# A change to a kernel

A Trainium2 kernel in Tile for eight cores. Each change is traced through the code before it is run; then its result is given, and at the end why.

## The inputs

From the reference program:

~~~python
D_MODEL = 1024
BATCH = 1
SEQ = 512
DEPTH = 2
GRID_W = 64
CTX_LEN = 256
N_MIXERS = 2
N_POOL_GROUPS = 4
POOL_WINDOWS = (2, 4, 8, 16)
POOL_GROUP_DIM = D_MODEL // N_POOL_GROUPS
HEAD_DIM = 128
N_Q_HEADS = D_MODEL // HEAD_DIM
N_KV_HEADS = 2
Q_PER_KV = N_Q_HEADS // N_KV_HEADS
QKV_DIM = (N_Q_HEADS + 2 * N_KV_HEADS) * HEAD_DIM
ROPE_THETA = 10000.0
Q_BLOCK = 128
D_FF = 4 * D_MODEL
N_MOD = 6
EPS = 1e-6
N_POOL_LAYERS = (DEPTH + 1) // 2
N_ATTN_LAYERS = DEPTH // 2
kernel_name = 'hybrid_pool_attn_dit_block'
_drawn_inputs = setup_float32
def setup_float32(seed: int = 0) -> dict:
    key = jax.random.key(0)
    ks = jax.random.split(key, 20)
    f32 = jnp.float32
    nrm = lambda k, shape: jax.random.normal(k, shape, f32)
    gain = lambda k, shape: 1.0 + 0.05 * nrm(k, shape)
    return {
        'x': nrm(ks[0], (BATCH, SEQ, D_MODEL)),
        'c': nrm(ks[1], (BATCH, D_MODEL)),
        'ctx': nrm(ks[2], (BATCH, CTX_LEN, D_MODEL)),
        'c_ctx': nrm(ks[3], (D_MODEL,)),
        'w_ada': nrm(ks[4], (DEPTH, D_MODEL, N_MOD * D_MODEL)) * (0.5 * D_MODEL ** -0.5),
        'b_ada': 0.01 * nrm(ks[5], (DEPTH, N_MOD * D_MODEL)),
        'g_mix_pre': gain(ks[6], (DEPTH, D_MODEL)),
        'g_mix_post': gain(ks[7], (DEPTH, D_MODEL)),
        'g_mlp_pre': gain(ks[8], (DEPTH, D_MODEL)),
        'g_mlp_post': gain(ks[9], (DEPTH, D_MODEL)),
        'w_pool': nrm(ks[10], (N_POOL_LAYERS, N_POOL_GROUPS, POOL_GROUP_DIM, POOL_GROUP_DIM)) * POOL_GROUP_DIM ** -0.5,
        'pool_scale': 1.0 + 0.1 * nrm(ks[11], (N_POOL_LAYERS, D_MODEL)),
        'w_qkv': nrm(ks[12], (N_ATTN_LAYERS, D_MODEL, QKV_DIM)) * D_MODEL ** -0.5,
        'g_q': gain(ks[13], (N_ATTN_LAYERS, HEAD_DIM)),
        'g_k': gain(ks[14], (N_ATTN_LAYERS, HEAD_DIM)),
        'w_o': nrm(ks[15], (N_ATTN_LAYERS, D_MODEL, D_MODEL)) * D_MODEL ** -0.5,
        'w_mlp_in': nrm(ks[16], (DEPTH, D_MODEL, D_FF)) * D_MODEL ** -0.5,
        'w_mlp_out': nrm(ks[17], (DEPTH, D_FF, D_MODEL)) * D_FF ** -0.5,
    }
def setup_float32(seed=0):
    import zlib
    import numpy as np
    out = dict(_drawn_inputs(seed))
    spreads = {}
    factors = {'g_mix_pre': 3.306, 'g_mix_post': 2.891, 'g_mlp_post': 2.846, 'g_q': 8.0, 'g_k': 8.0}
    for name, (base, spread) in spreads.items():
        noise = np.random.default_rng([zlib.crc32(name.encode()), seed]).standard_normal(out[name].shape)
        drawn = base * np.exp(spread * noise) if base else spread * noise
        out[name] = __import__('jax').numpy.asarray(drawn.astype(out[name].dtype))
    for name, factor in factors.items():
        out[name] = (out[name] * factor).astype(out[name].dtype)
    return out
def setup_inputs():
    return {k: jnp.asarray(v).astype(jnp.bfloat16) for k, v in setup_float32(0).items()}
~~~

## The kernel

This version passes the check below.

~~~python
import numpy as np
import concourse.bass as bass
from concourse import mybir
N = 8
SLOTS = 15
BULK = 3
GRID_W = 64
WINDOWS = (2, 4, 8, 16)
def input_shard_spec():
    return {"w_ada": (None, None, ("core_a", "core_b", "hbm"))}
def _window_starts(p):
    return min(max(64 * p - 8, 0), 432), min(max(32 * p - 8, 0), 208)
def _pool_tables():
    t = np.zeros((N, 128, 480), np.float32)
    for p in range(N):
        for (start, rows, base, L, own, n, col) in (
            (_window_starts(p)[0], 80, 0, 512, 64 * p, 64, 0),
            (_window_starts(p)[1], 48, 80, 256, 32 * p, 32, 64),
        ):
            for i in range(n):
                tok = own + i
                for g, w in enumerate(WINDOWS):
                    lo, hi = max(tok - w // 2, 0), min(tok + w - w // 2, L)
                    for s in range(lo, hi):
                        t[p, base + s - start, g * 96 + col + i] += 1.0 / (hi - lo)
                    t[p, base + tok - start, g * 96 + col + i] -= 1.0
                t[p, base + tok - start, 384 + col + i] = 1.0
    return t.astype(np.float16)
def _rope_tables():
    t = np.zeros((N, 128, 128), np.float32)
    inv = (10000.0 ** (-np.arange(0, 64, 2, dtype=np.float64) / 64))
    for p in range(N):
        tok = 64 * p + np.arange(64)
        row, col = tok // GRID_W, tok % GRID_W
        for d in range(128):
            ang = (row if d < 64 else col) * inv[d % 32]
            t[p, d, :64] = np.cos(ang)
            t[p, d, 64:] = np.sin(ang)
    return t
def _rotation():
    t = np.zeros((128, 128), np.float16)
    for d in range(128):
        if d % 64 < 32:
            t[d + 32, d] = -1.0
        else:
            t[d - 32, d] = 1.0
    return t
class _Order:
    def __init__(self, idle):
        self.now, self.at, self.tasks, self.idle = 0.0, {}, [], idle
    def add(self, prio, gen, ready=0.0):
        self.tasks.append([prio, gen, ready])
    def later(self, delay, fn):
        def once():
            fn()
            return
            yield
        self.tasks.append([-1, once(), self.now + delay])
    def event(self, key, delay):
        self.at[key] = self.now + delay
    def run(self):
        while self.tasks:
            when = lambda t: t[2] if isinstance(t[2], float) else self.at.get(t[2], 1e9)
            ready = [t for t in self.tasks if when(t) <= self.now]
            if ready:
                t = min(ready, key=lambda t: t[0])
            else:
                t = min(self.tasks, key=lambda t: (when(t), t[0]))
                assert when(t) < 1e9, [t[2] for t in self.tasks]
                self.idle(when(t) - self.now)
                self.now = when(t)
            try:
                got = next(t[1])
                t[2] = got if isinstance(got, tuple) else self.now + float(got)
            except StopIteration:
                self.tasks.remove(t)
def kernel(tc, ins, outs):
    nc = tc.nc
    bf, f16, f32 = mybir.dt.bfloat16, mybir.dt.float16, mybir.dt.float32
    A, Op, X = mybir.ActivationFunctionType, mybir.AluOpType, mybir.AxisListType.X
    out = outs[0]
    SCALE = 128.0 ** -0.5
    n = 32
    pool_tab = nc.inline_tensor(_pool_tables(), name="pool_tab")
    rope_tab = nc.inline_tensor(_rope_tables(), name="rope_tab")
    rot_tab = nc.inline_tensor(_rotation(), name="rot_tab")
    with (
        tc.sbuf_pool(name="one", bufs=1) as one,
        tc.sbuf_pool(name="wts", bufs=1) as wts,
        tc.sbuf_pool(name="work", bufs=1) as work,
        tc.psum_pool(name="psum", bufs=1) as psum,
    ):
        def ps(tag, shape, dt=f32):
            return psum.tile(shape, dt, name=tag, tag=tag, bufs={"big": 3, "mid": 2, "acc": 2, "sml": 1}[tag])
        def wk(tag, shape, dt, bufs):
            return work.tile(shape, dt, name=tag, tag=tag, bufs=bufs)
        def idle(gap):
            count = int((gap - 0.4) / 0.09)
            if count > 0:
                t = ps("sml", [128, 128])
                for _ in range(count):
                    nc.tensor.matmul(t[:], lhsT=ones[:], rhs=neg[:], start=True, stop=True)
        order = _Order(idle)
        def mm(o, lhsT, rhs, start, stop):
            cols = 1
            for d in rhs.shape[1:]:
                cols *= d
            order.now += max(0.026, cols * 0.000513)
            nc.tensor.matmul(o, lhsT=lhsT, rhs=rhs, start=start, stop=stop)
        nc.scalar.preload_act_table_set("natural_log_exp_and_others")
        pid_sp = nc.sync.partition_id()
        e0, e7 = (7 - pid_sp) // 7, pid_sp // 7
        why = "the core index is in range(8): e0 and e7 clamp the window at both ends"
        lat0 = nc.s_assert_within(pid_sp * 64 - 8 + e0 * 8 - e7 * 8, 0, 432, skip_runtime_bounds_check_because=why)
        ctx0 = nc.s_assert_within(pid_sp * 32 - 8 + e0 * 8 - e7 * 8, 0, 208, skip_runtime_bounds_check_because=why)
        cv = one.tile([16, 128], bf, name="cv")
        nc.sync.dma_start(out=cv[0:8, :], in_=ins["c"][0].rearrange("(a b) -> a b", b=128))
        nc.scalar.dma_start(out=cv[8:16, :], in_=ins["c_ctx"][:].rearrange("(a b) -> a b", b=128))
        idb = one.tile([128, 128], bf, name="idb")
        nc.gpsimd.memset(idb[:], 1.0)
        nc.gpsimd.affine_select(out=idb[:], in_=idb[:], compare_op=Op.is_equal, fill=0.0, base=0, pattern=[[-1, 128]], channel_multiplier=1)
        bulk = []
        def load(dst, src, limit=True):
            d = nc.sync.dma_start(out=dst, in_=src)
            if limit and len(bulk) >= BULK:
                tc.add_manual_dep(d.ins, bulk[-BULK].ins.name, mybir.DependencyInfo(mybir.DependencyClass.Sync, mybir.DependencyReason.DATA), reason="queue depth")
            bulk.append(d)
        def slot(shape):
            return wts.tile(shape, bf, name="slot", tag="slot", bufs=SLOTS)
        def rows(src, parts, width):
            per = 2048 // width
            ts = []
            for k in range(0, parts, per):
                t = slot([128, per, width])
                for h in range(0, per, per // 2):
                    load(t[:, h : h + per // 2], src(k + h, per // 2).rearrange("(k p) f -> p k f", p=128))
                ts.append(t)
            return lambda k: ts[k // per][:, k % per]
        def load_ada(i, limit):
            ts = []
            for k in (0, 2, 4, 6):
                t = wts.tile([128, 2, 768], bf, name="ada", tag="ada", bufs=4)
                load(t[:], ins["w_ada"][i, k * 128 : (k + 2) * 128, :].rearrange("(k p) f -> p k f", p=128), limit)
                ts.append(t)
            return ts
        ada0 = load_ada(0, False)
        xs = one.tile([128, 1024], bf, name="xs")
        nc.sync.dma_start(out=xs[0:80, :], in_=ins["x"][0, bass.ds(lat0, 80), :])
        nc.sync.dma_start(out=xs[80:128, :], in_=ins["ctx"][0, bass.ds(ctx0, 48), :])
        pid_act = nc.scalar.partition_id()
        v1 = one.tile([96, 128], bf, name="v1")
        nc.scalar.dma_start(out=v1[:], in_=ins["b_ada"][:, :].rearrange("l (a b) -> (l a) b", b=128))
        ptab = one.tile([128, 5, 96], f16, name="ptab")
        nc.scalar.dma_start(out=ptab[:], in_=pool_tab[bass.ds(pid_act, 1), :, :].rearrange("o p (g t) -> (o p) g t", g=5))
        v2 = one.tile([74, 128], bf, name="v2")
        for j, nm in enumerate(("g_mix_pre", "g_mix_post", "g_mlp_pre", "g_mlp_post")):
            nc.gpsimd.dma_start(out=v2[16 * j : 16 * j + 16, :], in_=ins[nm][:, :].rearrange("l (a b) -> (l a) b", b=128))
        nc.gpsimd.dma_start(out=v2[64:72, :], in_=ins["pool_scale"][:, :].rearrange("l (a b) -> (l a) b", b=128))
        nc.gpsimd.dma_start(out=v2[72:73, :], in_=ins["g_q"][:, :])
        nc.gpsimd.dma_start(out=v2[73:74, :], in_=ins["g_k"][:, :])
        rope = one.tile([128, 2, 64], f32, name="rope")
        nc.scalar.dma_start(out=rope[:], in_=rope_tab[bass.ds(pid_act, 1), :, :].rearrange("o p (a f) -> (o p) a f", a=2))
        rot = one.tile([128, 128], f16, name="rot")
        nc.scalar.dma_start(out=rot[:], in_=rot_tab[:, :])
        wpool = slot([128, 4, 2, 256])
        for g in (0, 2):
            load(wpool[:, g : g + 2], ins["w_pool"][0, g : g + 2].rearrange("g (k p) e -> p g k e", p=128))
        win, wout = [None, None], [None, None]
        def load_in(i):
            win[i] = rows(lambda k, m: ins["w_mlp_in"][i, k * 128 : (k + m) * 128, bass.ds(pid_sp * 512, 512)], 8, 512)
        def load_out(i):
            wout[i] = rows(lambda k, m: ins["w_mlp_out"][i, bass.ds(pid_sp * 512 + k * 128, m * 128), :], 4, 1024)
        load_in(0)
        ada1 = load_ada(1, True)
        load_out(0)
        wkv = rows(lambda k, m: ins["w_qkv"][0, k * 128 : (k + m) * 128, 1024:1536], 8, 512)
        wq = rows(lambda k, m: ins["w_qkv"][0, k * 128 : (k + m) * 128, 0:1024], 8, 1024)
        wo = rows(lambda k, m: ins["w_o"][0, k * 128 : (k + m) * 128, :], 8, 1024)
        load_in(1)
        load_out(1)
        ones = one.tile([128, 128], bf, name="ones")
        nc.vector.memset(ones[:], 1.0)
        neg = one.tile([128, 128], bf, name="neg")
        nc.vector.memset(neg[:], -1.0)
        eps = one.tile([128, 1], f32, name="eps")
        nc.vector.memset(eps[:], 1e-6)
        U3, U2 = (0, 1, 2), (0, 1)
        CH = {0: ((0, 4), (4, 8)), 1: ((0, 8),), 2: ((0, 8),)}
        mods_all = [one.tile([128, 8, 12], f32, name=f"mods_all{i}") for i in range(2)]
        mods_own = [one.tile([128, 12], f32, name=f"mods_own{i}") for i in range(2)]
        h_all = [{u: [one.tile([128, 8, (b - a) * n], f16, name=f"h_all{i}{u}{a}") for a, b in CH[u]] for u in us} for i, us in ((0, U3), (1, U2))]
        p_all = [{u: [one.tile([128, 8, 2 * n], bf, name=f"p_all{i}{u}{j}") for j in range(4)] for u in us} for i, us in ((0, U3), (1, U2))]
        k_all = [one.tile([128, 2, 8, n], f16, name=f"k_all{u}") for u in U3]
        v_all = [one.tile([128, 2, 8, n], bf, name=f"v_all{u}") for u in U3]
        o_all = [one.tile([128, 8, 256], bf, name=f"o_all{u}") for u in U2]
        shared = [*mods_all, *k_all, *v_all, *o_all]
        for i in range(2):
            for u in h_all[i]:
                shared += h_all[i][u] + p_all[i][u]
        with tc.collective(replica_groups=[list(range(N))], shared_outs=[t[:] for t in shared], sems=48) as cc:
            sems = iter(cc.sems)
            def gather(dst, src, pattern="R p f -> S p R f"):
                s = next(sems)
                return s, cc.remote_dma_broadcast_einops(dst, src, remote_sem=s, repeat=pattern), dst
            def alltoall(dst, src):
                s = next(sems)
                return s, cc.remote_dma_broadcast_einops(dst, src, remote_sem=s, rearrange="R p S f -> S p R f"), dst
            def arrive(t):
                cc.wait_inc(t[0], t[1], acquire=[t[2]])
            def ada_mods(i, w):
                mp = ps("sml", [128, 6, 2, 2])
                for k in range(8):
                    for j in range(6):
                        mm(mp[:, j], w[k // 2][:, k % 2, j * 128 : (j + 1) * 128], sil[:, k], k == 0 and j == 0, k == 7 and j == 5)
                nc.vector.tensor_reduce(mods_own[i][:], mp[:].rearrange("p j c h -> p (j c) h"), axis=X, op=Op.add)
                return gather(mods_all[i][:], mods_own[i][:])
            with tc.manual_schedule(engines={mybir.EngineType.PE, mybir.EngineType.DVE}):
                cT_ps = ps("mid", [128, 16], bf)
                nc.tensor.transpose(cT_ps[:], cv[:], idb[0:16, 0:16])
                cT = one.tile([128, 16], f32, name="cT")
                nc.vector.tensor_copy(cT[:], cT_ps[:])
                sg = one.tile([128, 16], f32, name="sg")
                nc.scalar.activation(sg[:], cT[:], A.Exp, scale=-1.0)
                nc.vector.tensor_scalar_add(sg[:], sg[:], 1.0)
                nc.vector.reciprocal(sg[:], sg[:])
                nc.vector.tensor_tensor(sg[:], sg[:], cT[:], op=Op.mult)
                sil = one.tile([128, 8, 2, 2], bf, name="sil")
                sgv = sg[:].rearrange("p (c k) -> p k c", c=2)
                nc.vector.tensor_copy(sil[:, :, :, 0], sgv)
                nc.vector.tensor_tensor(sil[:, :, :, 1], sgv, sil[:, :, :, 0], op=Op.subtract)
                b_ps = ps("mid", [128, 96], bf)
                nc.tensor.transpose(b_ps[:], v1[:], idb[0:96, 0:96])
                bT = one.tile([128, 2, 48], f32, name="bT")
                nc.vector.tensor_copy(bT[:], b_ps[:].rearrange("p (l j) -> p l j", l=2))
                for j in (1, 4):
                    nc.vector.tensor_scalar_add(bT[:, :, 8 * j : 8 * j + 8], bT[:, :, 8 * j : 8 * j + 8], 1.0)
                mx_ = {0: ada_mods(0, ada0)}
                g_ps = ps("mid", [128, 74], bf)
                nc.tensor.transpose(g_ps[:], v2[:], idb[0:74, 0:74])
                gT = one.tile([128, 74], f32, name="gT")
                nc.vector.tensor_copy(gT[:], g_ps[:])
                junk = one.tile([128, 1024], bf, name="junk")
                ss = one.tile([128, 1], f32, name="ss")
                sp = one.tile([128, 2], f32, name="sp")
                nc.scalar.activation(junk[:, 0:576], xs[:, 0:576], A.Square, accum_out=sp[:, 0:1])
                nc.vector.scalar_tensor_tensor(out=junk[:, 576:], in0=xs[:, 576:], scalar=1.0, in1=xs[:, 576:], op0=Op.mult, op1=Op.mult, accum_out=sp[:, 1:2])
                nc.vector.tensor_tensor(ss[:], sp[:, 0:1], sp[:, 1:2], op=Op.add)
                nc.scalar.activation(ss[:], ss[:], A.Ln, scale=1.0 / 1024, bias=eps[:])
                nc.scalar.activation(ss[:], ss[:], A.Exp, scale=-0.5)
                nc.vector.tensor_scalar(out=ptab[:, 0:4, :], in0=ptab[:, 0:4, :], scalar1=ss[:], scalar2=None, op0=Op.mult)
                idle(2.1)
                pd = []
                for u in U3:
                    t = ps("big", [128, 8, 2, n])
                    for c in range(8):
                        g = c // 2
                        mm(t[:, c], xs[:, c * 128 : (c + 1) * 128], ptab[:, g : 5 : 4 - g, n * u : n * u + n], True, True)
                    pd.append(t)
                psq = one.tile([128, 8, 128], bf, name="psq")
                ps2 = one.tile([128, 8], f32, name="ps2")
                nc.vector.tensor_tensor(ps2[:], gT[:, 64:72], gT[:, 64:72], op=Op.mult)
                nc.gpsimd.tensor_copy(psq[:], ps2[:].unsqueeze(2).to_broadcast([128, 8, 128]))
            mv = {}
            def gv(j, i):
                return gT[:, 16 * j + 8 * i : 16 * j + 8 * i + 8].unsqueeze(2).to_broadcast([128, 8, 2])
            def mod_vectors(i):
                arrive(mx_[i])
                mall = mods_all[i][:].rearrange("p r (j c) -> p (r j) c", c=2)
                v = {nm: one.tile([128, 8, 2], f32, name=f"{nm}_{i}") for nm in ("a1", "g1", "a2", "g2")}
                def plus(o, j, k=1):
                    nc.vector.tensor_tensor(o, mall[:, 8 * j : 8 * (j + k)], bT[:, i, 8 * j : 8 * (j + k)].unsqueeze(2).to_broadcast([128, 8 * k, 2]), op=Op.add)
                def times(nm, j):
                    nc.vector.tensor_tensor(v[nm][:], v[nm][:], gv(j, i), op=Op.mult)
                mv[i] = v
                plus(v["a1"][:], 1)
                times("a1", 0)
                yield
                plus(v["g1"][:], 2)
                times("g1", 1)
                if i == 0:
                    nc.vector.tensor_tensor(v["g1"][:], v["g1"][:], gT[:, 64:72].unsqueeze(2).to_broadcast([128, 8, 2]), op=Op.mult)
                plus(v["a2"][:], 4)
                times("a2", 2)
                v["s2"] = one.tile([128, 8, 2], f16, name=f"s2_{i}")
                plus(v["s2"][:], 3)
                plus(v["g2"][:], 5)
                times("g2", 3)
                if i == 1:
                    v["s1"] = one.tile([128, 8, 2], f32, name="s1_1")
                    plus(v["s1"][:], 0)
                    v["S1"] = one.tile([128, 2, 8, n], f16, name="S1")
                    for c in range(2):
                        nc.vector.tensor_copy(v["S1"][:, c], v["s1"][:, :, c].unsqueeze(2).to_broadcast([128, 8, n]))
            def col(v, u):
                return v[:, :, u // 2].unsqueeze(2).to_broadcast([128, 8, n])
            def stats(sq, lhsT=None):
                t = ps("sml", [128, n])
                for c in range(8):
                    mm(t[:], ones[:] if lhsT is None else lhsT[:, c], sq[:, c, :], c == 0, c == 7)
                r = wk("r", [128, n], f32, 3)
                nc.scalar.activation(r[:], t[:], A.Ln, scale=1.0 / 1024, bias=eps[:])
                nc.scalar.activation(r[:], r[:], A.Exp, scale=-0.5)
                return r[:].unsqueeze(1).to_broadcast([128, 8, n])
            def norm(src, g, u, lhsT=None):
                sq = wk("sq", [128, 8, n], bf, 3)
                nc.scalar.activation(sq[:], src, A.Square)
                z = wk("z", [128, 8, n], f32, 4)
                nc.vector.tensor_tensor(z[:], src, col(g, u), op=Op.mult)
                yield 0.65
                r = stats(sq, lhsT)
                return z, r
            def post_norm(u, y, g, xin, xout, lhsT=None):
                z, r = yield from norm(y, g, u, lhsT)
                nc.vector.tensor_tensor(z[:], z[:], r, op=Op.mult)
                nc.vector.tensor_tensor(xout, z[:], xin, op=Op.add)
            x1 = [one.tile([128, 8, n], f32, name=f"x1{u}") for u in U3]
            x2 = [one.tile([128, 8, n], f32, name=f"x2{u}") for u in U3]
            x3 = [one.tile([128, 8, n], f32, name=f"x3{u}") for u in U2]
            hx, px, kx, vx = {}, {}, {}, {}
            def mlp_input(i, u, x):
                z, r = yield from norm(x, mv[i]["a2"], u)
                hx[i, u] = []
                for (a, b), dst in zip(CH[u], h_all[i][u]):
                    h = wk(f"h{b - a}", [128, (b - a) * n], f16, 3)
                    nc.vector.tensor_tensor(h[:].rearrange("p (c t) -> p c t", t=n), z[:, a:b], r[:, a:b], op=Op.mult)
                    def send(dst=dst, h=h, b=b):
                        hx[i, u].append(gather(dst[:], h[:]))
                        if b == 8:
                            order.event(("h", i, u), 2.4 if u == 0 else 3.0)
                    order.later(1.0 + 0.025 * b, send)
            def start(u):
                dT = wk("dT", [128, 8, n], f16, 3)
                nc.vector.tensor_tensor(dT[:], pd[u][:, :, 0], col(mv[0]["a1"], u), op=Op.mult)
                yield 0.45
                y = ps("mid" if u else "acc", [128, 8, n])
                for c in range(8):
                    g, e = c // 2, c % 2
                    for k in range(2):
                        mm(y[:, c], wpool[:, g, k, e * 128 : (e + 1) * 128], dT[:, 2 * g + k], k == 0, k == 1)
                yield from post_norm(u, y[:], mv[0]["g1"], pd[u][:, :, 1], x1[u][:], psq)
                yield 1.7
                yield from mlp_input(0, u, x1[u][:])
            bias = [one.tile([128, 4, 2], f32, name=f"bias{i}") for i in range(2)]
            def shift_bias(i):
                t = ps("sml", [128, 4, 2])
                for f in range(4):
                    for k in range(8):
                        mm(t[:, f], win[i](k)[:, f * 128 : (f + 1) * 128], mv[i]["s2"][:, k], k == 0, k == 7)
                nc.vector.tensor_copy(bias[i][:], t[:])
                yield 0.0
            def mlp(i, u):
                yield ("h", i, u)
                banks = [ps("big", [128, k, 8 * n]) for k in (2, 1, 1)]
                up = [banks[0][:, 0], banks[0][:, 1], banks[1][:, 0], banks[2][:, 0]]
                act = wk("act", [128, 4, 8 * n], bf, 2)
                def evac(f):
                    r = wk("relu", [128, 8 * n], f16, 3)
                    nc.scalar.activation(r[:], up[f], A.Relu, bias=bias[i][:, f, u // 2 : u // 2 + 1])
                    nc.vector.tensor_tensor(act[:, f], r[:], r[:], op=Op.mult)
                pieces = list(zip(CH[u], h_all[i][u], hx[i, u]))
                for j, ((a, b), t, x) in enumerate(pieces):
                    arrive(x)
                    hv = t[:].rearrange("p r (c t) -> p r c t", t=n)
                    for f in range(4):
                        for k in range(a, b):
                            mm(up[f].rearrange("p (r t) -> p r t", t=n), win[i](k)[:, f * 128 : (f + 1) * 128], hv[:, :, k - a, :],
                               k == 0 and f != 1, k == 7 and f != 0)
                        if b == 8 and f > 0:
                            for e in (0, 1) if f == 1 else (f,):
                                evac(e)
                        yield 0.0
                px[i, u] = []
                for j in range(4):
                    po = wk("po", [128, 8, 2, n], bf, 5)
                    dn = ps("mid", [128, 2, 8 * n])
                    for f in range(4):
                        for c in range(2):
                            mm(dn[:, c], wout[i](f)[:, (2 * j + c) * 128 : (2 * j + c + 1) * 128], act[:, f], f == 0 and c == 0, f == 3 and c == 1)
                    pov, dnv = po[:].rearrange("p r c t -> p c r t"), dn[:].rearrange("p c (r t) -> p c r t", t=n)
                    if j % 2 == 0:
                        nc.scalar.copy(pov, dnv)
                    else:
                        nc.vector.tensor_copy(pov, dnv)
                    def send(j=j, po=po):
                        px[i, u].append(alltoall(p_all[i][u][j][:], po[:].rearrange("p r c t -> p r (c t)")))
                        if j == 3:
                            order.event(("p", i, u), 2.3)
                            order.event(("sent", i, u), 0.0)
                    order.later(0.85, send)
                    yield 0.0
            def sum_parts(i, u):
                yield ("p", i, u)
                m = ps("acc", [128, 8, n])
                for j in range(4):
                    arrive(px[i, u][j])
                    for r in range(8):
                        mm(m[:, 2 * j : 2 * j + 2].rearrange("p c t -> p (c t)"), idb[:], p_all[i][u][j][:, r, :], r == 0, r == 7)
                return m
            gcos = one.tile([128, 2, 64], f32, name="gcos")
            rq = one.tile([128, 2, 128], f16, name="rq")
            def head_consts():
                for j in range(2):
                    nc.vector.tensor_scalar(out=rq[:, j], in0=rot[:], scalar1=gT[:, 72 + j : 73 + j], scalar2=None, op0=Op.mult)
                    nc.vector.tensor_scalar(out=gcos[:, j], in0=rope[:, 0], scalar1=gT[:, 72 + j : 73 + j], scalar2=None, op0=Op.mult)
                yield 0.0
            def head_norm(src, heads):
                w = heads * n
                sq = wk("sq", [128, 256], bf, 3)[:, 0:w]
                nc.scalar.activation(sq, src, A.Square)
                yield 0.45 if heads == 2 else 0.65
                t = ps("mid", [128, w])
                mm(t[:], ones[:], sq, True, True)
                r = wk("hr", [128, 256], f32, 2)[:, 0:w]
                nc.scalar.activation(r, t[:], A.Ln, scale=1.0 / 128, bias=eps[:])
                nc.scalar.activation(r, r, A.Exp, scale=-0.5)
                qn = wk("qn", [128, 256], f16, 2)[:, 0:w]
                nc.vector.tensor_tensor(qn, src, r, op=Op.mult)
                return qn
            def rotate(qn, heads, j, u, out_t):
                w = heads * n
                rp = ps("mid", [128, w])
                mm(rp[:], rq[:, j], qn, True, True)
                sl = slice(n * u, n * u + n)
                t1 = wk("t1", [128, 256], f32, 2)[:, 0:w].rearrange("p (h t) -> p h t", t=n)
                nc.vector.tensor_tensor(t1, qn.rearrange("p (h t) -> p h t", t=n), gcos[:, j, sl].unsqueeze(1).to_broadcast([128, heads, n]), op=Op.mult)
                t2 = wk("t2", [128, 256], f32, 2)[:, 0:w].rearrange("p (h t) -> p h t", t=n)
                nc.vector.tensor_tensor(t2, rp[:].rearrange("p (h t) -> p h t", t=n), rope[:, 1, sl].unsqueeze(1).to_broadcast([128, heads, n]), op=Op.mult)
                nc.vector.tensor_tensor(out_t, t1, t2, op=Op.add)
            h1 = [one.tile([128, 8, n], f16, name=f"h1{u}") for u in U3]
            qT = [one.tile([128, 8, n], f16, name=f"qT{u}") for u in U2]
            vt = [one.tile([128, 2, 2, 128], bf, name=f"vt{u}") for u in U3]
            def middle(u):
                m = yield from sum_parts(0, u)
                yield from post_norm(u, m[:], mv[0]["g2"], x1[u][:], x2[u][:])
                yield 1.7
                yield ("mv", 1)
                z, r = yield from norm(x2[u][:], mv[1]["a1"], u)
                hz = wk("hz", [128, 8, n], f16, 2)
                nc.vector.tensor_tensor(hz[:], z[:], r, op=Op.mult)
                nc.vector.tensor_tensor(h1[u][:], hz[:], mv[1]["S1"][:, u // 2], op=Op.add)
                yield 1.8
                kv = ps("acc", [128, 4, n])
                for j in (2, 3, 0, 1):
                    for k in range(8):
                        mm(kv[:, j], wkv(k)[:, j * 128 : (j + 1) * 128], h1[u][:, k], k == 0, k == 7)
                vo = wk("vo", [128, 2, n], bf, 2)
                nc.scalar.copy(vo[:], kv[:, 2:4])
                def send_v():
                    vx[u] = gather(v_all[u][:], vo[:], "R p h t -> S p h R t")
                    order.event(("v", u), 2.2)
                order.later(0.5, send_v)
                if u < 2:
                    order.event(("h1", u), 0.0)
                kn = yield from head_norm(kv[:, 0:2].rearrange("p h t -> p (h t)"), 2)
                ko = wk("ko", [128, 2, n], f16, 2)
                if u < 2:
                    yield 1.1
                    rotate(kn, 2, 1, u, ko[:])
                else:
                    nc.vector.tensor_scalar(out=ko[:].rearrange("p h t -> p (h t)"), in0=kn, scalar1=gT[:, 73:74], scalar2=None, op0=Op.mult)
                yield 0.7 if u < 2 else 1.2
                kx[u] = gather(k_all[u][:], ko[:], "R p h t -> S p h R t")
                order.event(("k", u), 2.1)
            def queries(u):
                yield ("h1", u)
                q = ps("acc", [128, 8, n])
                for j in range(8):
                    for k in range(8):
                        mm(q[:, j], wq(k)[:, j * 128 : (j + 1) * 128], h1[u][:, k], k == 0, k == 7)
                    if j % 2:
                        yield 0.0
                qn = yield from head_norm(q[:].rearrange("p h t -> p (h t)"), 8)
                yield 1.6
                rotate(qn, 8, 0, u, qT[u][:])
                order.event(("q", u), 1.3)
            def values(u):
                yield ("v", u)
                arrive(vx[u])
                t = ps("mid", [128, 2, 2, 128], bf)
                for hk in range(2):
                    for j in range(2):
                        nc.tensor.transpose(t[:, hk, j], v_all[u][:, hk, 4 * j : 4 * j + 4].rearrange("p r t -> p (r t)"), idb[:])
                nc.vector.tensor_copy(vt[u][:], t[:])
            mxs = one.tile([128, 2, 2, 2], f32, name="mxs")
            mq = one.tile([128, 4], f32, name="mq")
            dg = one.tile([128, 4, 128], bf, name="dg")
            def qtile(u, hk):
                return qT[u][:, 4 * hk : 4 * hk + 4].rearrange("p h t -> p (h t)")
            def keys(ku, hk):
                return k_all[ku][:, hk].rearrange("p r t -> p (r t)")
            def maxima():
                yield ("k", 0)
                arrive(kx[0])
                yield ("k", 1)
                arrive(kx[1])
                for u in U2:
                    yield ("q", u)
                    for hk in range(2):
                        s = ps("big", [128, 2, 256])
                        for ku in range(2):
                            mm(s[:, ku], qtile(u, hk), keys(ku, hk), True, True)
                        nc.vector.reduce_max(mxs[:, u, hk, 0:1], s[:].rearrange("p a b -> p (a b)"), axis=X)
                        yield 0.0
                yield ("k", 2)
                arrive(kx[2])
                with tc.manual_schedule(engines={mybir.EngineType.DVE}):
                    for u in U2:
                        s = ps("big", [128, 2, 256])
                        for hk in range(2):
                            mm(s[:, hk], qtile(u, hk), keys(2, hk), True, True)
                        nc.vector.tensor_reduce(mxs[:, u, :, 1], s[:], axis=X, op=Op.max)
                        nc.vector.tensor_tensor(mq[:, 2 * u : 2 * u + 2], mxs[:, u, :, 0], mxs[:, u, :, 1], op=Op.max)
                        for hk in range(2):
                            t = 2 * u + hk
                            nc.vector.tensor_scalar(out=dg[:, t], in0=idb[:], scalar1=mq[:, t : t + 1], scalar2=None, op0=Op.mult)
                        order.event(("m", u), 1.6 + 0.9 * u)
            def attend(u):
                yield ("m", u)
                pT = wk("pT", [128, 2, 6, 128], f16, 2)
                for hk in range(2):
                    s = ps("big", [128, 4, 128])
                    for c in range(4):
                        mm(s[:, c], k_all[c // 2][:, hk, 4 * (c % 2) : 4 * (c % 2) + 4].rearrange("p r t -> p (r t)"), qtile(u, hk), True, False)
                        mm(s[:, c], neg[:], dg[:, 2 * u + hk], False, True)
                    nc.scalar.activation(pT[:, hk, 0:4], s[:], A.Exp, scale=SCALE)
                s = ps("big", [128, 2, 2, 128])
                for hk in range(2):
                    for c in range(2):
                        mm(s[:, hk, c], k_all[2][:, hk, 4 * c : 4 * c + 4].rearrange("p r t -> p (r t)"), qtile(u, hk), True, False)
                        mm(s[:, hk, c], neg[:], dg[:, 2 * u + hk], False, True)
                nc.scalar.activation(pT[:, :, 4:6], s[:], A.Exp, scale=SCALE)
                yield 1.5
                o = ps("mid", [128, 2, 2, 128])
                for hk in range(2):
                    for a in range(2):
                        for c in range(6):
                            mm(o[:, a, hk], ones[:] if a else vt[c // 2][:, hk, c % 2], pT[:, hk, c], c == 0, c == 5)
                rs = wk("rs", [128, 256], f32, 2)
                nc.scalar.activation(rs[:], o[:, 1].rearrange("p h q -> p (h q)"), A.Ln)
                nc.scalar.activation(rs[:], rs[:], A.Exp, scale=-1.0)
                oT = wk("oT", [128, 8, n], bf, 2)
                nc.vector.tensor_tensor(oT[:].rearrange("p h t -> p (h t)"), o[:, 0].rearrange("p h q -> p (h q)"), rs[:], op=Op.mult)
                yield 1.3
                y = ps("acc", [128, 8, n])
                for c in range(8):
                    for h in range(8):
                        mm(y[:, c], wo(h)[:, c * 128 : (c + 1) * 128], oT[:, h], h == 0, h == 7)
                    if c % 2:
                        yield 0.0
                yield from post_norm(u, y[:], mv[1]["g1"], x2[u][:], x3[u][:])
                yield 1.7
                yield from mlp_input(1, u, x3[u][:])
            def final(u):
                m = yield from sum_parts(1, u)
                x4 = wk("x4", [128, 8, n], bf, 2)
                yield from post_norm(u, m[:], mv[1]["g2"], x3[u][:], x4[:])
                yield 1.7
                if u == 0:
                    yield ("sent", 1, 1)
                f = ps("acc", [128, 256], bf)
                for c in range(8):
                    nc.tensor.transpose(f[32 * (c // 2) : 32 * (c // 2) + 32, (c % 2) * 128 : (c % 2) * 128 + 128], x4[:, c], idb[:])
                oo = wk("oo", [128, 256], bf, 2)
                nc.vector.tensor_copy(oo[:], f[:])
                yield 0.5
                arrive(gather(o_all[u][:], oo[:]))
                for q in range(4):
                    eng = nc.sync if q % 2 == 0 else nc.scalar
                    eng.dma_start(
                        out=out[0, :, q * 256 : q * 256 + 256].rearrange("(r w t) f -> w t r f", w=2, t=n)[u],
                        in_=o_all[u][32 * q : 32 * q + 32])
            def vectors(i):
                if i == 1:
                    yield 9.0
                    mx_[1] = ada_mods(1, ada1)
                    yield 12.0
                yield from ((0.0 for _ in mod_vectors(i)))
                order.event(("mv", 1), 0.0)
            first = mod_vectors(0)
            next(first)
            order.now = 11.9
            def rest():
                for _ in first:
                    pass
                yield 0.9
                yield from shift_bias(0)
                yield from head_consts()
            order.add(0, start(0), 11.5)
            order.add(1, start(1), 11.51)
            order.add(3, rest(), 11.505)
            order.add(2, start(2), 11.52)
            order.add(3.5, vectors(1), 11.5)
            for u in U3:
                order.add(30 + u, mlp(0, u), 11.5)
                order.add(6 - u, middle(u), 11.5)
                order.add(44 + u, values(u), 11.5)
            for u in U2:
                order.add(42 + u, queries(u), 11.5)
                order.add(8 + u, attend(u), 11.5)
                order.add(40 + u, mlp(1, u), 11.5)
                order.add(46 - u, final(u), 11.5)
            order.add(7, maxima(), 11.5)
            def late_bias():
                yield ("h1", 1)
                yield 4.0
                yield from shift_bias(1)
            order.add(45.5, late_bias(), 11.5)
            with tc.manual_schedule(engines={mybir.EngineType.PE}):
                order.run()
~~~

## The check

Each version is built for the chip and then run in the instruction-level simulator with its race detector on. The run must end, and the outputs must be finite and agree with the reference within bounds. A version can fail by a data race, a semaphore race, a deadlock, NaN or inf, wrong values, a read of memory that it has not written, or a refusal by the build. The simulator fills memory that was never written with NaN and refuses most reads of bytes that still belong to an earlier tile. Tile gives a tile its slot at its first write; tiles of one tag take their slots in the order in which the code first writes them, while other ready work may be reordered; a deadlock over slots is found when the kernel is built.

## Change 1, to the kernel above

~~~diff
--- before.py
+++ after.py
@@ -95,7 +95,7 @@
         def wk(tag, shape, dt, bufs):
             return work.tile(shape, dt, name=tag, tag=tag, bufs=bufs)
         def idle(gap):
-            count = int((gap - 0.4) / 0.09)
+            count = int((gap - 0.2) / 0.09)
             if count > 0:
                 t = ps("sml", [128, 128])
                 for _ in range(count):
@@ -172,6 +172,7 @@
             wout[i] = rows(lambda k, m: ins["w_mlp_out"][i, bass.ds(pid_sp * 512 + k * 128, m * 128), :], 4, 1024)
         load_in(0)
         ada1 = load_ada(1, True)
+        held = len(bulk)
         load_out(0)
         wkv = rows(lambda k, m: ins["w_qkv"][0, k * 128 : (k + m) * 128, 1024:1536], 8, 512)
         wq = rows(lambda k, m: ins["w_qkv"][0, k * 128 : (k + m) * 128, 0:1024], 8, 1024)
@@ -319,15 +320,20 @@
             hx, px, kx, vx = {}, {}, {}, {}
             def mlp_input(i, u, x):
                 z, r = yield from norm(x, mv[i]["a2"], u)
+                if i == 0:
+                    order.event(("stats", u), 0.0)
                 hx[i, u] = []
                 for (a, b), dst in zip(CH[u], h_all[i][u]):
                     h = wk(f"h{b - a}", [128, (b - a) * n], f16, 3)
                     nc.vector.tensor_tensor(h[:].rearrange("p (c t) -> p c t", t=n), z[:, a:b], r[:, a:b], op=Op.mult)
                     def send(dst=dst, h=h, b=b):
                         hx[i, u].append(gather(dst[:], h[:]))
-                        if b == 8:
-                            order.event(("h", i, u), 2.4 if u == 0 else 3.0)
+                        if b == CH[u][0][1]:
+                            order.event(("h", i, u), (2.0 if i == 0 else 1.4) + (0.0 if u == 0 else 0.9))
+                        if (i, u, b) == (0, 0, 4):
+                            hold.append(cc.last_trigger)
                     order.later(1.0 + 0.025 * b, send)
+            hold = []
             def start(u):
                 dT = wk("dT", [128, 8, n], f16, 3)
                 nc.vector.tensor_tensor(dT[:], pd[u][:, :, 0], col(mv[0]["a1"], u), op=Op.mult)
@@ -370,6 +376,8 @@
                                 evac(e)
                         yield 0.0
                 px[i, u] = []
+                order.event(("up", i, u), 0.0)
+                yield 0.0
                 for j in range(4):
                     po = wk("po", [128, 8, 2, n], bf, 5)
                     dn = ps("mid", [128, 2, 8 * n])
@@ -383,15 +391,16 @@
                         nc.vector.tensor_copy(pov, dnv)
                     def send(j=j, po=po):
                         px[i, u].append(alltoall(p_all[i][u][j][:], po[:].rearrange("p r c t -> p r (c t)")))
+                        order.event(("p", i, u, j), 1.9 if i == 0 else 1.3)
                         if j == 3:
-                            order.event(("p", i, u), 2.3)
                             order.event(("sent", i, u), 0.0)
                     order.later(0.85, send)
                     yield 0.0
             def sum_parts(i, u):
-                yield ("p", i, u)
+                yield ("p", i, u, 0)
                 m = ps("acc", [128, 8, n])
                 for j in range(4):
+                    yield ("p", i, u, j)
                     arrive(px[i, u][j])
                     for r in range(8):
                         mm(m[:, 2 * j : 2 * j + 2].rearrange("p c t -> p (c t)"), idb[:], p_all[i][u][j][:, r, :], r == 0, r == 7)
@@ -438,8 +447,10 @@
                 hz = wk("hz", [128, 8, n], f16, 2)
                 nc.vector.tensor_tensor(hz[:], z[:], r, op=Op.mult)
                 nc.vector.tensor_tensor(h1[u][:], hz[:], mv[1]["S1"][:, u // 2], op=Op.add)
-                yield 1.8
-                kv = ps("acc", [128, 4, n])
+                order.event(("h1", u), 1.7)
+            def keys_values(u):
+                yield ("h1", u)
+                kv = ps("big", [128, 4, n])
                 for j in (2, 3, 0, 1):
                     for k in range(8):
                         mm(kv[:, j], wkv(k)[:, j * 128 : (j + 1) * 128], h1[u][:, k], k == 0, k == 7)
@@ -449,8 +460,7 @@
                     vx[u] = gather(v_all[u][:], vo[:], "R p h t -> S p h R t")
                     order.event(("v", u), 2.2)
                 order.later(0.5, send_v)
-                if u < 2:
-                    order.event(("h1", u), 0.0)
+                order.event(("kv", u), 0.1)
                 kn = yield from head_norm(kv[:, 0:2].rearrange("p h t -> p (h t)"), 2)
                 ko = wk("ko", [128, 2, n], f16, 2)
                 if u < 2:
@@ -463,7 +473,7 @@
                 order.event(("k", u), 2.1)
             def queries(u):
                 yield ("h1", u)
-                q = ps("acc", [128, 8, n])
+                q = ps("big", [128, 8, n])
                 for j in range(8):
                     for k in range(8):
                         mm(q[:, j], wq(k)[:, j * 128 : (j + 1) * 128], h1[u][:, k], k == 0, k == 7)
@@ -489,6 +499,7 @@
             def keys(ku, hk):
                 return k_all[ku][:, hk].rearrange("p r t -> p (r t)")
             def maxima():
+                yield ("kv", 2)
                 yield ("k", 0)
                 arrive(kx[0])
                 yield ("k", 1)
@@ -508,16 +519,17 @@
                         s = ps("big", [128, 2, 256])
                         for hk in range(2):
                             mm(s[:, hk], qtile(u, hk), keys(2, hk), True, True)
-                        nc.vector.tensor_reduce(mxs[:, u, :, 1], s[:], axis=X, op=Op.max)
-                        nc.vector.tensor_tensor(mq[:, 2 * u : 2 * u + 2], mxs[:, u, :, 0], mxs[:, u, :, 1], op=Op.max)
                         for hk in range(2):
                             t = 2 * u + hk
+                            nc.vector.reduce_max(mxs[:, u, hk, 1:2], s[:, hk], axis=X)
+                            nc.vector.tensor_tensor(mq[:, t : t + 1], mxs[:, u, hk, 0:1], mxs[:, u, hk, 1:2], op=Op.max)
                             nc.vector.tensor_scalar(out=dg[:, t], in0=idb[:], scalar1=mq[:, t : t + 1], scalar2=None, op0=Op.mult)
-                        order.event(("m", u), 1.6 + 0.9 * u)
+                            order.event(("m", u, hk), 0.9 + 0.65 * t)
             def attend(u):
-                yield ("m", u)
+                yield ("m", u, 0)
                 pT = wk("pT", [128, 2, 6, 128], f16, 2)
                 for hk in range(2):
+                    yield ("m", u, hk)
                     s = ps("big", [128, 4, 128])
                     for c in range(4):
                         mm(s[:, c], k_all[c // 2][:, hk, 4 * (c % 2) : 4 * (c % 2) + 4].rearrange("p r t -> p (r t)"), qtile(u, hk), True, False)
@@ -529,7 +541,7 @@
                         mm(s[:, hk, c], k_all[2][:, hk, 4 * c : 4 * c + 4].rearrange("p r t -> p (r t)"), qtile(u, hk), True, False)
                         mm(s[:, hk, c], neg[:], dg[:, 2 * u + hk], False, True)
                 nc.scalar.activation(pT[:, :, 4:6], s[:], A.Exp, scale=SCALE)
-                yield 1.5
+                yield 0.9
                 o = ps("mid", [128, 2, 2, 128])
                 for hk in range(2):
                     for a in range(2):
@@ -571,9 +583,9 @@
                         in_=o_all[u][32 * q : 32 * q + 32])
             def vectors(i):
                 if i == 1:
-                    yield 9.0
+                    yield ("up", 0, 0)
                     mx_[1] = ada_mods(1, ada1)
-                    yield 12.0
+                    yield 6.0
                 yield from ((0.0 for _ in mod_vectors(i)))
                 order.event(("mv", 1), 0.0)
             first = mod_vectors(0)
@@ -583,8 +595,9 @@
                 for _ in first:
                     pass
                 yield 0.9
+                yield from head_consts()
+                yield ("stats", 0)
                 yield from shift_bias(0)
-                yield from head_consts()
             order.add(0, start(0), 11.5)
             order.add(1, start(1), 11.51)
             order.add(3, rest(), 11.505)
@@ -593,16 +606,16 @@
             for u in U3:
                 order.add(30 + u, mlp(0, u), 11.5)
                 order.add(6 - u, middle(u), 11.5)
+                order.add(4 if u == 2 else 40.1 + u / 8, keys_values(u), 11.5)
                 order.add(44 + u, values(u), 11.5)
             for u in U2:
                 order.add(42 + u, queries(u), 11.5)
                 order.add(8 + u, attend(u), 11.5)
                 order.add(40 + u, mlp(1, u), 11.5)
-                order.add(46 - u, final(u), 11.5)
+                order.add(46 + u if u == 0 else 39, final(u), 11.5)
             order.add(7, maxima(), 11.5)
             def late_bias():
-                yield ("h1", 1)
-                yield 4.0
+                yield ("kv", 2)
                 yield from shift_bias(1)
             order.add(45.5, late_bias(), 11.5)
             with tc.manual_schedule(engines={mybir.EngineType.PE}):
~~~

### Trace

1. Hunks in order.
   - `idle` subtracts 0.2 instead of 0.4, so there are more filler matmuls on tag `sml`.
   - `held = len(bulk)` is assigned.
   - `mlp_input` fires `("stats", u)`, fires `("h", i, u)` from the first piece with shorter delays, and appends `cc.last_trigger` to `hold`.
   - `mlp` fires `("up", i, u)` and yields once more.
   - The `p` events are per `j`; `sum_parts` yields between `j` with an `acc` tile open.
   - K/V leaves `middle` for `keys_values`; `kv` and `q` move from `acc` to `big`.
   - `maxima` waits for `("kv", 2)`; its reductions and `m` events become per `hk`.
   - `attend` yields per `hk` and uses 0.9 for 1.5.
   - `vectors(1)` waits for `("up", 0, 0)`; `shift_bias(0)` waits for `("stats", 0)`; `late_bias` waits for `("kv", 2)`; `final(1)` takes priority 39.

2. `idle`: does the new constant alter a result? The 2.1 call gives int(1.9/0.09) = 21 matmuls into an `sml` tile that nothing reads. Every `sml` user (`stats`, `shift_bias`, `ada_mods`) writes its tile in one piece with no yield, so the single slot turns over. Closed.

3. `held` is not read, and `hold` is only appended to. `hold = []` follows the `def` but is bound before `order.run()` calls `send`. `cc.last_trigger` is an attribute of `cc` whose definition is left out; its value is only appended to `hold`, so that value decides nothing here.

4. `("h", 0, 0)` now fires at `b == 4`. Could `pieces = list(zip(CH[u], h_all[i][u], hx[i, u]))` see only one entry? The two sends are due 1.1 and 1.2 after the norm, both at priority -1. The event follows the first by 2.0 (1.4 for layer 1). Any task at priority 30 or 40 yields to a due send, so both entries exist. For u=1,2 the first piece ends at 8, so there is one send and one entry. Closed.

5. `sum_parts` with `acc` (2 slots): could three be open with PE in program order? `p` events of `mlp(0,0)` are about 1.05 apart (8 matmuls of 256 columns at 0.131). `mlp(0,1)` needs about 4.2 of up-projection before its first part, so m(0,0) is complete before m(0,1) opens. The square and the multiply in `norm` release `m`; neither needs later PE work. In layer 1, `final(0)` at 46 is held back while `mlp(1,1)` at 41 is ready, and `final(1)` may open first. That makes two tiles. By the time `f` is written, after 0.65 and 1.7 of yields, the other sum has its four short groups in. Each `j` group is finished before the next `start` in that bank, so the clearing of written bits, which the Trainium skill's PSUM page describes as spanning the whole bank, harms no open partial sum.

6. `kv` and `q` on `big` (3 slots) look most dangerous. `mlp` opens three `big` tiles and yields after each `f`. A `kv` left open over `yield 0.45` needs a later PE matmul in `head_norm` before `qn` releases it. Could an `mlp` begin between, making `banks[2]` wait on a matmul placed after it? Run `_Order`:
   - `start(0)` puts its pieces out near 17.5, `start(1)` near 18.6, `start(2)` near 18.8.
   - The `h` events fall near 19.6, 21.5 and 21.7.
   - `mlp(0,0)` runs 19.5 to about 29, with 48 matmuls of `ada_mods` (1.25) after its up phase. By 29 both other `h` events are past.
   - So the three `mlp` tasks run back to back at priorities 30 to 32, always ready through `yield 0.0`.
   - `keys_values(0)` and `(1)` at 40.1 and 40.225 therefore first run after `mlp(0,2)`.
   - `keys_values(2)` at 4 needs `("h1", 2)`, which follows all sends of `mlp(0,2)`; `mlp(1,0)` needs `attend(0)`, which needs k of u=2.

   No `kv` overlaps an open `mlp` set.

7. Count `big` from there. kv0 takes 0.83, with its norm matmul due 0.45 later. kv1 runs before kv0's norm. q0 is the third tile; kv1's norm comes among q0's yields. q1 opens when kv0 and kv1 are gone. `keys_values(2)` comes after q1's norm. `maxima` writes four `s` tiles beside kv2: two slots rotate, each released by a `reduce_max`. No cycle arises.

8. `qn` has 2 slots: kv0 rotates, then kv1, then q0's `qn` is written and rotated, and q1's is written after that. At most two are live. `vo` and `ko` reuse for u=2 waits only on finished sends.

9. Is each read preceded by its write in the trace?
   - `bias[0]`: `("stats", 0)` fires near 16.4 and the product is done by about 17.5, before `mlp(0,0)` at 19.5.
   - `bias[1]`: `late_bias` at 45.5 is ready once kv2 is done (T). `maxima` uses about 1.05 after T+0.1, then it runs, well before `mlp(1,0)`.
   - `vt[2]`: the v event is at T+2.7, while k2 is at about T+3.8 and `("m", 0, 0)` later; `values(2)` has a free gap before `attend(0)` reads.
   - `mv[1]`: `("mv", 1)` guards `middle`. `rq` and `gcos` come earlier than before.

10. `maxima`: `reduce_max(mxs[:, u, hk, 1:2], s[:, hk], axis=X)` reads [128,256] from PSUM into an SBUF [128,1]; `mq[:, t:t+1]` joins two SBUF columns. The tensor operations are legal for VectorE. `mxs[..., 0]` for both `u` comes from the earlier loop. `dg[:, t]` is emitted before its event.

11. `attend(1)` at priority 9: could its `s` tiles land inside `mlp(1,0)`'s up phase? Its last `big` use follows `("m", 1, 1)`, 2.85 after the maxima. `attend(0)` still has 0.9, 1.3, 64 matmuls of `wo`, two norms and 1.4 ahead before `("h", 1, 0)`. It is earlier by several microseconds, so the banks do not meet.

12. Collectives: sends use 2 + 7 + 20 + 6 + 2 = 37 of 48 semaphores, one per transfer, as the diff adds none. Each `arrive` is traced after its own `gather`, and all cores share one trace, so no send sits behind a wait that needs it.

13. Forecast: the riskiest new access is `kv` in `big`, held over a yield. The back-to-back `mlp(0,u)` order and the wait `yield ("h1", u)` keep it away from `banks`. What remains open is only the unprinted `cc.last_trigger`. The version is expected to finish with right values.

Verdict before the run: it passes the check (chance of passing: 80 in 100).

### Result

The version passed the check.

## Why change 1 passed

A near version deadlocked:

~~~text
concourse.bass_interp.DeadlockException: Deadlock detected!
Tile acc_1244 (needed by I-1245, InstMatmult from kernel.py::109) is waiting for a slot of tag 'acc' (without tag= or offset=, a tile's tag is its name) of pool 'psum' (bufs=2); all of that tag's slots are held by acc_1187, acc_1197.
If the tiles on a line above must be live at the same time, raise bufs= for their tag or give some of them another tag.
Core 0, ins I-1246, InstMatmult from kernel.py::109 deadlocked waiting for instruction I-1245, InstMatmult from kernel.py::109 to start in instruction I-1246
[cut]
~~~

From that version to this one:

~~~diff
--- before.py
+++ after.py
@@ -451,5 +451,5 @@
             def keys_values(u):
                 yield ("h1", u)
-                kv = ps("acc", [128, 4, n])
+                kv = ps("big", [128, 4, n])
                 for j in (2, 3, 0, 1):
                     for k in range(8):
~~~

`kv` is the easiest place to break. `keys_values` fills it, then stops at `kn = yield from head_norm(...)`, and only a matmul traced after that yield lets `qn` release it. `sum_parts` likewise keeps `m` open over `yield ("p", i, u, j)`. PE runs in traced order, so a tile awaiting a slot blocks every later matmul.

`"acc": 2` cannot hold such an `m` and two `kv` together. While `middle(2)` waits between its parts, `keys_values(0)` and `keys_values(1)`, at 40.1 and 40.225, are ready. The near version allocated `kv` with `ps("acc", ...)`. Its message shows `acc_1244` waiting at I-1245 with both slots held by acc_1187 and acc_1197. The gap of 10 ids fits one tile and eight matmuls of a part of `m`, and 47 has room for the 32 matmuls of a `kv`. So the holders are likely m(0,2) and kv0, and the waiter kv1. The message does not name them.

`kv = ps("big", [128, 4, n])` keeps `kv` out of `acc` while `m` is open there. `big` has three slots, and by then the `mlp(0, u)` tasks, at priorities 30 to 32, have finished with their `banks`. The rule is the code's `bufs` and traced order, confirmed by the message. Tile's deadlock report for the near version means that nothing of it reached a chip.

The trace in hindsight. The forecast was right. Steps 6 and 7 decided it: `kv` in `big` stays clear of `banks`, and kv0, kv1 and q0 fit its three slots. Recounted, the 21 fillers, the 1.05 and 4.2 phases, the 0.83 of a `kv`, the 2.85 event delay and the 37 of 48 semaphores all hold.

Step 5 counted `acc` for m(0,0) with m(0,1) and for layer 1, but did not run m(0,2), open between parts while the K/V tasks are ready. By the ids in its message, that is likely the place where the near version stopped. The clock times in steps 6 to 9 are estimates of `_Order`. Step 3 rested on the unprinted `cc.last_trigger`; the pass settles that doubt for the build.

To carry over. When a change splits a task or adds a yield while a PSUM tile is open, list for each pool tag the tiles whose release needs a matmul traced later, and check that every task able to run in the gap finds a slot within `bufs`.
